# A change to a kernel

A Trainium2 kernel in raw Bass. Each change is traced through the code before it is run; then its result is given, and at the end why.

## The inputs

From the reference program:

~~~python
D_MODEL = 1024
BATCH = 1
SEQ = 512
DEPTH = 1
N_MEM = 256
D_MIX = D_MODEL
D_A = D_MIX // 4
D_B = D_MIX // 4
D_C = D_MIX // 2
H_A = 4
H_B = 4
H_C = 4
DH_A = D_A // H_A
DH_B = D_B // H_B
DH_C = D_C // H_C
CHUNK = 128
CONV_B = 31
CONV_C = 4
CONV_F = 3
N_XHEADS = 4
DH_X = D_MODEL // N_XHEADS
D_FF = ((8 * D_MODEL // 3 + 255) // 256) * 256
D_IN = 2 * D_A + 2 * D_B + 2 * D_C + 2 * H_C
RMS_EPS = 1e-6
LN_EPS = 1e-5
DEPTH_2 = 2
NSA_HEADS = 8
NSA_KV_GROUPS = 2
NSA_HPG = NSA_HEADS // NSA_KV_GROUPS
NSA_HEAD_DIM = 64
NSA_WIDTH = NSA_HEADS * NSA_HEAD_DIM
NSA_KV_WIDTH = NSA_KV_GROUPS * NSA_HEAD_DIM
NSA_N_KV = 6
CMP_BLOCK = 32
CMP_STRIDE = 16
SEL_BLOCK = 64
SEL_TOP_N = 16
WINDOW = 512
NSA_QBLOCK = 64
POOL_WINDOWS = (2, 4, 8, 16)
POOL_GROUPS = len(POOL_WINDOWS)
POOL_WIDTH = D_MODEL - NSA_WIDTH
POOL_GROUP_DIM = POOL_WIDTH // POOL_GROUPS
A_IN = NSA_WIDTH + NSA_N_KV * NSA_KV_WIDTH + 3 * NSA_HEADS + POOL_WIDTH
GLA_HEADS = 4
GLA_KEY_WIDTH = D_MODEL // 2
def setup_inputs(seed=0):
    out = dict(first_inputs(seed))
    for name, value in second_inputs(seed + 1).items():
        if name != "x":
            out[name + "_2"] = value
    return out
def setup_inputs(seed=0):
    import zlib
    import numpy as np
    out = dict(_drawn_inputs(seed))
    spreads = {}
    factors = {'b_igate': 64.0,
     'ln_a_g': 8.0,
     'ln_a_b': 8.0,
     'conv_b_b': 4.263,
     'gn_b_g': 8.0,
     'gn_b_b': 8.0,
     'conv_c_b': 3.972,
     'hn_c_g': 7.498,
     'skip_c': 8.0,
     'norm_x_g': 8.0,
     'norm_mem_g': 8.0,
     'norm_ffn_g': 4.052,
     'conv_f_b': 5.231,
     'a_cmp_pos_2': 7.066,
     'a_cmp_b1_2': 39.956,
     'c_gate_b_2': 5.258}
    for name, (base, spread) in spreads.items():
        noise = np.random.default_rng([zlib.crc32(name.encode()), seed]).standard_normal(out[name].shape)
        drawn = base * np.exp(spread * noise) if base else spread * noise
        out[name] = __import__('jax').numpy.asarray(drawn.astype(out[name].dtype))
    for name, factor in factors.items():
        out[name] = (out[name] * factor).astype(out[name].dtype)
    return out
~~~

## The kernel

This version passes the check below. Parts that the changes do not touch are left out, as marked.

~~~python
from contextlib import ExitStack
import numpy as np
import concourse.bass as bass
from concourse import mybir
F32 = mybir.dt.float32
F32R = mybir.dt.float32r
BF16 = mybir.dt.bfloat16
ACT = mybir.ActivationFunctionType
ALU = mybir.AluOpType
AX = mybir.AxisListType
P = 128
D = 1024
S = 512
# ... lines 14 to 32 left out
START, END = {}, {}
# ... lines 34 to 37 left out
N_TILES = _at
NORMS = ["mix", "mem", "xat", "ffn", "fin", "ln1a", "ln2a", "ln1b", "ln2b"]
LAYER_NORMS = NORMS[5:]
KEPT = ["ln1a", "ln2a", "ln1b"]
LATE = ["xat", "ffn", "fin"]
BEFORE_STAGE = {"mix": "mix_in", "xat": "xq", "ffn": "glu0", "fin": "nsa_in", "ln1a": "mlp_a", "ln2a": "gla_in",
# ... lines 44 to 80 left out
def weight_stream(i):
# ... lines 82 to 98 left out
    first = len(tiles)
# ... lines 100 to 103 left out
    memory = tiles[first:]
    for at, tile in zip(K_TILE + V_TILE, memory):
        tiles[first + at] = tile
# ... lines 107 to 220 left out
def memory_map(nc):
# ... lines 222 to 257 left out
    end = nc.sbuf_usable_end
# ... lines 259 to 264 left out
    assert e <= end, (e, end)
# ... lines 266 to 278 left out
    assert e <= end
# ... lines 280 to 286 left out
    assert e <= end, (e, end)
# ... lines 288 to 293 left out
    e = fill(arena, [("a_g", [S]), ("q_g", [4, S]), ("k_g", [4, S]), ("v_g", [TB, D]), ("gz", [S]), ("gt", [S]),
                     ("gb", [S]), ("decay", [4, 8]), ("ss_g", [TB]), ("rstd_g", [TB])])
    assert e <= end, (e, end)
    fill(y, [("att_g", [2, TB, P]), ("kd_tok", [2, TB, P]), ("kt_g", [4, S])])
# ... lines 298 to 307 left out
        self.misc = ctx.enter_context(nc.psum_tensor("misc", [P, 4, 512], F32))[:]
# ... lines 309 to 320 left out
    def sem(self, name):
        if name not in self.sems:
            self.sems[name] = self.ctx.enter_context(self.nc.semaphore(name))
        return self.sems[name]
# ... lines 325 to 332 left out
class Parts:
    def __init__(self, first, n, rest):
        self.first, self.n, self.rest = first, n, rest
    def __getitem__(self, at):
        rows, k = at
        return self.first[rows, k] if k < self.n else self.rest[rows, k]
class Own:
    def __init__(self, engine, sem, base=0):
        self.engine, self.sem, self.base, self.n = engine, sem, base, 0
# ... lines 342 to 350 left out
def blk(b, n=P):
    return slice(b * n, (b + 1) * n)
def bf(ap):
    return ap.bitcast(F32)
def tensor_program(pr, pe):
    nc, m, acc, misc, sem = pr.nc, pr.m, pr.acc, pr.misc, pr.sem
    mm, turn = nc.tensor.matmul, nc.tensor.transpose
# ... lines 358 to 378 left out
    def opening_of(t0, first_tile, hi, lo, high, ready, before, kc=KC, also=None, ready_before=None):
# ... lines 380 to 394 left out
    def pair_opening(t0, hi, lo, high, ready, before, alone, free, also=None):
# ... lines 396 to 419 left out
    def tokens(t0, width, hi, lo, blocks, ready=None, beside=None, banks=None):
        per = TILE // width
        tiles = KC // per
        for j in range(tiles):
            pe.wait_ge(sem("weights_split"), t0 + j + 1)
            w_hi, w_lo = (m[w][:, (t0 + j) % RING].rearrange("p k n -> p (k n)") for w in ("w_hi", "w_lo"))
            for b in range(blocks):
                per_bank = 512 // width
                first, final = b % per_bank == 0, b % per_bank == per_bank - 1
                if banks is None:
                    if j == 0 and first:
# ... lines 431 to 434 left out
                for i in range(per):
                    k = j * per + i
                    mm(out, hi[:, k, blk(b)], w_hi[:, blk(i, width)], start=k == 0 and first, stop=False)
# ... lines 438 to 447 left out
        before = chunks_before(norm)
# ... lines 449 to 474 left out
    def sum_features(name, part):
# ... lines 476 to 481 left out
        first = N_TILES if name == LAYER_NORMS[-1] else START[BEFORE_STAGE[name]]
        pe.wait_ge(sem("tile_out"), first)
        mm(misc[:, 0, :], ones, m["h"][:, KC - 1], start=False, stop=True).then_inc(sem("ln_mean"), 1)
        sum_squares(name)
        if first < N_TILES:
            idle_products(4, first % RING)
# ... lines 488 to 532 left out
        bank = pr.values_bank(j // 2)
# ... lines 534 to 612 left out
    for head in range(1, 4):
# ... lines 614 to 703 left out
    def glu_group(g, first=0):
        t0, n, before = START["glu%d" % g], GLU_GROUPS[g], sum(GLU_GROUPS[:g])
        for j in range(first, 2 * n):
# ... lines 707 to 716 left out
    def nsa_tile(j, after=None):
# ... lines 718 to 725 left out
    def compress(first):
        def after(k):
            for at in (first + 2 * k, first + 2 * k + 1):
# ... lines 729 to 797 left out
        bank = misc[:, 2 + tb % 2]
# ... lines 799 to 840 left out
    for g in (2, 3):
        pool_out(g)
    n_values(len(BATCHES) - 1)
    def nsa_opening():
        first = START["nsa_out"]
        slots = [(first + j) % RING for j in range(3)]
        for j in range(3):
            claim(first + j)
        for k in (4, 5, 6, 7, 0, 1, 2, 3):
            if k >= 4:
                pe.wait_ge(sem("pool_high"), k - 3)
            elif k == 0:
                pe.wait_ge(sem("n_y_high"), TB)
            for slot in slots:
                mm(acc[:, slot], m["w_hi"][:, slot, k], y_hi[:, k], start=k == 4, stop=False)
                mm(acc[:, slot], m["w_lo"][:, slot, k], y_hi[:, k], start=False, stop=False)
            if k >= 4:
                pe.wait_ge(sem("n_pool"), k - 3)
            elif k == 0:
                pe.wait_ge(sem("n_y"), TB)
            for slot in slots:
                last = mm(acc[:, slot], m["w_hi"][:, slot, k], y_lo[:, k], start=False, stop=k == 3)
                if k == 3:
                    last.then_inc(sem("tile_done"), 1)
    def normed_stage(name, norm):
        for c in range(3, KC):
            if c == HALF + 1:
                sum_features(norm, 0)
            dense(START[name] + c, (START[name] + c) % RING, y_hi, y_lo)
        sum_features(norm, 1)
    def mlp_group(name, g, norm, high, next_norm=None):
        t0 = g * 16 + START[name]
        opening(t0, START[name], norm)
        for j in range(3, 8):
            dense(t0 + j, (START[name] + j) % RING, x_hi, x_lo)
        opening_of(t0 + 8, START[name] + 8, y_hi, y_lo, high, "tile_out", g * 8, ready_before=t0)
        for c in range(3, KC):
            if next_norm and c == HALF + 1:
                sum_features(next_norm, 0)
            dense(t0 + 8 + c, (START[name] + 8 + c) % RING, y_hi, y_lo)
        if next_norm:
            sum_features(next_norm, 1)
    def mlp(name, norm, high, next_norm):
        with pe.Fori(0, GROUPS - 1) as g:
            mlp_group(name, g, norm, high)
        mlp_group(name, GROUPS - 1, norm, high, next_norm)
    nsa_opening()
    normed_stage("nsa_out", "ln1a")
    mlp("mlp_a", "ln1a", "mlp_a_high", "ln2a")
    stage("gla_in", x_hi, x_lo, 4, norm="ln2a")
    gate_w2 = pr.view("gate_w2").rearrange("p (h n) -> p h n", h=4)
    pe.wait_ge(sem("tile_out"), START["gla_in"] + 1)
    for head in range(4):
        mm(misc[:, head, :], gate_w2[0:16, head], m["a_g"][0:16], start=True, stop=True).then_inc(sem("gla_z"), 1)
        t = START["gla_in"] + 4 + head
        dense(t, t % RING, x_hi, x_lo)
    dense(START["gla_in"] + 8, START["gla_in"] % RING, x_hi, x_lo)
    def r_tile(c, beside=None):
        t = START["gla_in"] + 17 + c
        slot = t % RING
        out = acc[:, 1 - c % 2]
        pe.wait_ge(sem("weights_split"), t + 1)
        pe.wait_ge(sem("tile_out"), START["gla_in"] + (14, 17)[c] if c < 2 else t - 1)
        for k in range(KC):
            mm(out, m["w_hi"][:, slot, k], x_hi[:, k], start=k == 0, stop=False)
            mm(out, m["w_hi"][:, slot, k], x_lo[:, k], start=False, stop=False)
            last = mm(out, m["w_lo"][:, slot, k], x_hi[:, k], start=False, stop=k == KC - 1)
            if k == KC - 1:
                last.then_inc(sem("tile_done"), 1)
            if beside:
                beside(k)
    def gla_scores(head):
        pe.wait_ge(sem("gla_k"), 4)
        if head:
            pe.wait_ge(sem("gla_att"), 2 * head)
            pe.wait_ge(sem("gla_kd"), head)
        for n in range(8):
            last = mm(misc[blk(n % 2, 64), 0, blk(n // 2, 64)], m["kt_g"][:, head, blk(n, 64)],
                      m["q_g"][:, head, blk(n, 64)], start=True, stop=True)
        last.then_inc(sem("gla_scores"), 1)
# ... lines 921 to 938 stand in the diff
        return bank[:, blk(tb % 2, 256)]
    def gla_out(head):
        pe.wait_ge(sem("gla_att"), 2 * head + 2)
        if head == 3:
            pe.wait_ge(sem("gla_kd"), 4)
            pe.wait_ge(sem("gla_state"), 28)
        elif head:
            pe.wait_ge(sem("gla_scaled"), head)
        for tb in range(TB):
            mm(o_bank(head, tb), m["att_g"][:, head % 2, tb], m["v_g"][:, tb, blk(head, 256)], start=tb % 2 == 0, stop=False)
        for tb in range(TB):
            out = o_bank(head, tb)
            for n in (2 * tb, 2 * tb + 1):
                if n:
                    pe.wait_ge(sem("gla_state"), 7 * head + n)
                    last = mm(out[blk(n % 2, 64)], m["q_g"][:, head, blk(n, 64)], m["state"][:, head % 2, n - 1],
                              start=False, stop=tb % 2 == 1)
            last.then_inc(sem("gla_o"), 1)
    def gla_feature(head, e):
        pe.wait_ge(sem("gla_scaled"), head + 1)
        c = 2 * head + e
        if c in (0, 7):
            pe.wait_ge(sem("gla_att"), 8)
        else:
            pe.wait_ge(sem("gla_gained"), c)
        bank = misc[:, c // 7]
        for tb in range(TB):
            last = turn(bank[:, blk(tb)], m["y_tok"][:, tb, blk(e)], ident)
        last.then_inc(sem("gla_y_turned"), 1)
    def feature_beside(head, e, step):
        def beside(k):
            if k == step:
                gla_feature(head, e)
        return beside
# ... lines 973 to 993 stand in the diff
    r_tile(4)
    gla_out(3)
    r_tile(5)
    gla_feature(2, 0)
    r_tile(6, feature_beside(2, 1, 3))
    gla_feature(3, 0)
    r_tile(7, feature_beside(3, 1, 5))
    pe.wait_ge(sem("tile_out"), END["gla_in"] - 1)
    opening_of(START["gla_out"], START["gla_out"], y_hi, y_lo, "gla_high", "gla_y", 0)
    normed_stage("gla_out", "ln1b")
    mlp("mlp_b", "ln1b", "mlp_b_high", "ln2b")
def scalar_program(pr, act):
    nc, m, acc, misc, sem = pr.nc, pr.m, pr.acc, pr.misc, pr.sem
    f = nc.scalar.activation
    z = m["z"]
    own = Own(act, sem("act_step"))
    def out(t, slot, dst, func=ACT.Copy, src=None, **more):
        act.wait_ge(sem("tile_done"), t + 1)
        f(dst, acc[:, slot] if src is None else src, func, **more).then_inc(sem("tile_out"), 1)
    def out_wide(t, last, dst, func=ACT.Copy, src=None):
        act.wait_ge(sem("tile_done"), last + 1)
        f(dst, acc[:, t % RING] if src is None else src, func).then_inc(sem("tile_out"), 1)
    def rsqrt(dst, src, scale, eps, name):
        own.link(f(dst, src, ACT.Ln, bias=eps, scale=scale))
        f(dst, dst, ACT.Exp, scale=-0.5).then_inc(sem(name), 1)
    def square(name, k, src, n=S):
        if k >= 3:
            act.wait_ge(sem("norm_added"), chunks_before(name) + k - 1)
        dst = m["sq"][:, k % 2, 0:n] if k else pr.norm_banks(name, n)[0]
        f(dst, src[:, k], ACT.Square).then_inc(sem("norm_sq"), 1)
    def high_chunks(name, high, keep, chunks=range(KC + 1)):
        before = chunks_before(name)
        for k in chunks:
            if k < KC:
                act.wait_ge(sem("norm_scaled"), scaled_before(name) + k + 1)
                high(k)
            if k and keep:
                act.wait_ge(sem("norm_ready"), before + k)
                keep(k - 1)
    def logs():
        nc.scalar.preload_act_table_set("natural_log_exp_and_others")
    def rms_rstd(name, n=S):
        rstd, summed, _ = pr.norm_banks(name, n)
        act.wait_ge(sem("norm_summed"), NORMS.index(name) + 1)
        rsqrt(rstd, summed, 1.0 / D, RMS_EPS, "norm_rstd")
    def rms_high(name, hi, n=S, chunks=range(KC + 1)):
        banks = pr.norm_banks(name, n)[2]
        def high(k):
            f(hi[:, k], banks[k % 3], ACT.Copy).then_inc(sem("norm_high"), 1)
        high_chunks(name, high, None, chunks)
    def residual_rms(name, t0, gain):
        logs()
        for k in range(KC):
            act.wait_ge(sem("tile_out"), t0 + k + 1)
            if k >= 2:
                act.wait_ge(sem("norm_ready"), chunks_before(name) + k - 1)
            own.link(f(pr.late_bank(k), m["h"][:, k], ACT.Copy, scale=pr.col(gain, k)))
            f(m["x_hi"][:, k], pr.late_bank(k), ACT.Copy).then_inc(sem("norm_high"), 1)
            square(name, k, m["h"])
        act.wait_ge(sem("norm_summed"), NORMS.index(name) + 1)
        rsqrt(m["r_late"], pr.norm_banks(name)[1], 1.0 / D, RMS_EPS, "norm_rstd")
    def residual_ln(name, t0):
        logs()
        i = LAYER_NORMS.index(name)
        for k in range(HALF):
            act.wait_ge(sem("ln_centred"), HALF * i + k + 1)
            square(name, k, m["h"])
        for k in range(HALF, KC):
            act.wait_ge(sem("tile_out"), t0 + k + 1)
            square(name, k, m["h"])
        rstd, _, banks = pr.norm_banks(name)
        act.wait_ge(sem("ln_mean"), 2 * i + 2)
        act.wait_ge(sem("norm_added"), chunks_before(name) + KC - 1)
        f(m["sq"][:, 0], misc[:, 0, :], ACT.Square, scale=1.0 / D).then_inc(sem("ln_mean_sq"), 1)
        act.wait_ge(sem("ln_var"), i + 1)
        rsqrt(rstd, rstd, 1.0, LN_EPS, "norm_rstd")
        bias, at = name[:3] + "_b", KC * (name[3] == "b")
        alpha_b = m["alpha_b"][:, 16 * (name[2] == "2"):]
        def high(k):
            f(m["x_hi"][:, k], banks[k % 3], ACT.Identity, bias=pr.col(bias, at + k)).then_inc(sem("norm_high"), 1)
# ... lines 1074 to 1154 left out
        bank = acc[:, 3]
        f(bank, bank, ACT.Copy, scale=pr.col("hn_c_g", head)).then_inc(sem("cell_gained"), 1)
# ... lines 1157 to 1166 left out
    for head in range(1, 4):
# ... lines 1168 to 1230 left out
        t0, before = START["glu%d" % g], sum(GLU_GROUPS[:g])
# ... lines 1232 to 1352 left out
    def v_out(part):
        t = t0 + 9 + 4 * part
        for b in range(TB):
            if b < TB - 1:
                act.wait_ge(sem("gla_v"), (TB - 1) * part + b + 1)
                f(m["v_g"][:, b, blk(part, 512)], acc[:, (t + b) % RING], ACT.Copy).then_inc(sem("tile_out"), 1)
            else:
                out_wide(t + b, t + 3, m["v_g"][:, b, blk(part, 512)])
# ... lines 1361 to 1377 left out
    def gla_kd(head):
        act.wait_ge(sem("gla_turned"), head + 1)
        if head >= 2:
            act.wait_ge(sem("gla_update"), 7 * head - 7)
        f(m["kd_tok"][:, head % 2], misc[:, 3, :].rearrange("p (b n) -> p b n", b=TB), ACT.Copy).then_inc(sem("gla_kd"), 1)
    def o_bank(head, tb):
        bank = misc[:, 2 + tb // 2] if head == 3 else acc[:, 2 + tb // 2]
# ... lines 1385 to 1396 left out
    gla_kd(0)
    v_out(1)
    r_out(0)
    gla_kd(1)
    r_out(1)
    logs()
    gla_kd(2)
# ... lines 1404 to 1406 left out
    gla_kd(3)
# ... lines 1408 to 1414 left out
    def y_high(first, end):
        act.wait_ge(sem("gla_o"), 16)
        for c in range(first, end):
# ... lines 1418 to 1427 left out
def vector_program(pr, dve):
    nc, m, acc, misc, sem = pr.nc, pr.m, pr.acc, pr.misc, pr.sem
# ... lines 1430 to 1438 left out
        before = chunks_before(name)
# ... lines 1440 to 1448 left out
        before = chunks_before(name)
# ... lines 1450 to 1535 left out
    def take(t, slot, c, first=None):
        dve.wait_ge(sem("tile_out"), t)
        dve.wait_ge(sem("tile_done"), t + 1)
        if first is not None:
            own.link(v.tensor_tensor(first, acc[:, slot], h[:, c], ALU.add))
# ... lines 1541 to 1550 left out
    def stage_add(name):
        def add(k, first=None):
            t = START[name] + k
            take(t, t % RING, k, first)
# ... lines 1555 to 1580 left out
        before = own.n
# ... lines 1582 to 1607 left out
    for head in range(4):
# ... lines 1609 to 1611 left out
    before = own.n
# ... lines 1613 to 1642 left out
    before = own.n - TB
# ... lines 1644 to 1666 left out
        for sb, bank, at, counted in ((0, misc[:, 0], 0, 1), (1, misc[:, 1], 0, 2), (3, misc[:, 1], 3 * P, 2),
                                      (2, acc[:, 2], 0, 3)):
# ... lines 1669 to 1705 left out
        bank = acc[:, 3]
# ... lines 1707 to 1715 left out
    for head in range(1, 4):
# ... lines 1717 to 1778 left out
        t0, before = START["glu%d" % g], sum(GLU_GROUPS[:g])
# ... lines 1780 to 1928 left out
        for g in range(2):
            for i in range(heads):
                prob = m["p_n"][:, b % 3, g, i * n:(i + 1) * n]
                last = v.tensor_scalar(prob, prob, r[:, g, i:i + 1], None, ALU.mult)
            last.then_inc(sem("n_scaled"), 1)
    def n_low(tb):
        dve.wait_ge(sem("n_y_high"), tb + 1)
        v.tensor_tensor(m["y_lo"][:, 0:4, blk(tb)], misc[:, 2 + tb % 2].rearrange("p (j n) -> p j n", j=4),
                        bf(m["y_hi"][:, 0:4, blk(tb)]), ALU.subtract).then_inc(sem("n_y"), 1)
    pool_low(0)
    n_max(0)
    n_max(1)
    n_scale(0)
    dve.wait_ge(sem("cmp_turned"), 2)
    v.tensor_copy(m["pct"][:, 4:8], misc[:, 2, :].rearrange("p (j n) -> p j n", j=4)).then_inc(sem("cmp_pt"), 1)
    n_scale(1)
    pool_order = [(g, k) for g in (2, 3) for k in range(g + 4)]
    for b in range(len(BATCHES)):
        tb, br, c0, heads = BATCHES[b]
        n = heads * (tb + 1) * P
        if b == 0:
            n_max(2)
            pool_low(1)
        elif b < len(BATCHES) - 1:
            n_scale(b + 1)
        if b + 3 < len(BATCHES):
            n_max(b + 3)
        if b < len(pool_order):
            pool_step(*pool_order[b])
        if b and BATCHES[b - 1][0] < tb:
            n_low(tb - 1)
    for g in (2, 3):
        pool_low(g)
    n_low(TB - 1)
    residual_ln("ln1a", START["nsa_out"], stage_add("nsa_out"))
    def mlp(name, norm):
        def up(g):
            for j in range(8):
                t, slot = g * 16 + (START[name] + j), (START[name] + j) % RING
                dve.wait_ge(sem(name + "_relu"), g * 8 + (j + 1))
                v.tensor_tensor(acc[:, slot], acc[:, slot], z[:, slot], ALU.mult).then_inc(sem(name + "_product"), 1)
                dve.wait_ge(sem(name + "_high"), g * 8 + (j + 1))
                v.tensor_tensor(m["y_lo"][:, j], acc[:, slot], bf(m["y_hi"][:, j]), ALU.subtract)\
                    .then_inc(sem("tile_out"), 1)
        def down(g, c, first=None):
            take(g * 16 + (START[name] + 8 + c), (START[name] + 8 + c) % RING, c, first)
        with dve.Fori(0, GROUPS - 1) as g:
            up(g)
            for c in range(KC):
                down(g, c)
        up(GROUPS - 1)
        residual_ln(norm, START[name] + 16 * (GROUPS - 1) + 8, lambda c, first=None: down(GROUPS - 1, c, first))
    mlp("mlp_a", "ln2a")
    t0 = START["gla_in"]
    gz, gt, gb = m["gz"], m["gt"], m["gb"]
    own.mark(v.memset(m["att_g"], 0.0))
    per_chunk = gb.rearrange("p (n c) -> p n c", c=GLA_CHUNK)
    for head in range(4):
        dve.wait_ge(sem("gla_ln"), head + 1)
        own.link(v.scalar_tensor_tensor(gz, gz, 0.0, gt, ALU.min, ALU.subtract))
        v.tensor_tensor_scan(gb, pr.view("keep"), gz, 0.0, ALU.mult, ALU.add).then_inc(sem("gla_b"), 1)
        dve.wait_ge(sem("gla_exp"), 3 * head + 2)
        own.mark(v.tensor_tensor(m["kt_g"][:, head], m["k_g"][:, head], gt, ALU.mult))
        own.mark(v.scalar_tensor_tensor(m["q_g"][:, head], m["q_g"][:, head], float(P) ** -0.5, gz, ALU.mult, ALU.mult))
        own.settle()
        v.tensor_tensor(gz.rearrange("p (n c) -> p n c", c=GLA_CHUNK),
                        per_chunk[:, :, GLA_CHUNK - 1:].to_broadcast([P, 8, GLA_CHUNK]), per_chunk, ALU.subtract)\
            .then_inc(sem("gla_rest"), 1)
        dve.wait_ge(sem("gla_exp"), 3 * head + 3)
        v.tensor_tensor(m["k_g"][:, head], m["k_g"][:, head], gz, ALU.mult).then_inc(sem("gla_k"), 1)
    def gla_local(head):
        dve.wait_ge(sem("gla_scores"), head + 1)
        if head >= 2:
            dve.wait_ge(sem("gla_o"), 4 * head - 4)
        for odd in range(2):
            rows = blk(odd, 64)
            v.tensor_tensor(m["att_g"][rows, head % 2, :, blk(odd, 64)], misc[rows, 0, 0:256].rearrange("p (b n) -> p b n", b=TB),
                            pr.view("gla01")[rows].unsqueeze(1).to_broadcast([64, TB, GLA_CHUNK]), ALU.mult)\
                .then_inc(sem("gla_att"), 1)
    def gla_states(head, first, end):
        state = m["state"][:, head % 2]
# ... lines 2010 to 2016 stand in the diff
                dve.wait_ge(sem("gla_state"), i)
                v.scalar_tensor_tensor(state[:, n], state[:, n - 1], m["decay"][:, head, n:n + 1], update,
                                       ALU.mult, ALU.add).then_inc(sem("gla_state"), 1)
    def o_bank(head, tb):
        bank = misc[:, 2 + tb // 2] if head == 3 else acc[:, 2 + tb // 2]
        return bank[:, blk(tb % 2, 256)]
    def gla_scale(head):
        dve.wait_ge(sem("gla_rstd"), head + 1)
        if head:
            dve.wait_ge(sem("gla_y_turned"), 2 * head)
        for tb in range(TB):
            last = v.tensor_scalar(m["y_tok"][:, tb], o_bank(head, tb), m["rstd_g"][:, tb:tb + 1], None, ALU.mult)
            if tb < TB - 1:
                own.mark(last)
        last.then_inc(sem("gla_scaled"), 1)
    def gla_gain(c):
        dve.wait_ge(sem("gla_y_turned"), c + 1)
        dve.wait_ge(sem("tile_out"), t0 + 17 + c + 1)
        v.scalar_tensor_tensor(m["r_g"][c], misc[:, c // 7], pr.col("gla_g", c % 2), m["r_g"][c], ALU.mult, ALU.mult)\
            .then_inc(sem("gla_gained"), 1)
    gla_local(0)
    gla_states(0, 0, 7)
    gla_local(1)
    gla_states(1, 0, 7)
    gla_local(2)
    gla_states(2, 0, 2)
    gla_scale(0)
    gla_states(2, 2, 7)
    gla_local(3)
    gla_gain(0)
    gla_states(3, 0, 1)
    gla_gain(1)
    gla_states(3, 1, 2)
    gla_scale(1)
    gla_states(3, 2, 7)
    gla_gain(2)
    gla_gain(3)
    gla_scale(2)
    gla_gain(4)
    gla_gain(5)
    gla_scale(3)
    def y_low(first, end):
        for c in range(first, end):
            dve.wait_ge(sem("gla_high"), c + 1)
            v.tensor_tensor(m["y_lo"][:, c], m["r_g"][c], bf(m["y_hi"][:, c]), ALU.subtract).then_inc(sem("gla_y"), 1)
    y_low(0, 4)
    gla_gain(6)
    y_low(4, 6)
    gla_gain(7)
    y_low(6, KC)
    residual_ln("ln1b", START["gla_out"], stage_add("gla_out"))
    mlp("mlp_b", "ln2b")
def gpsimd_program(pr, pool):
    nc, m, sem = pr.nc, pr.m, pr.sem
    def split(slot, t, turn):
        pool.wait_ge(sem("weights_in%d" % slot), turn * 16)
        if not isinstance(t, int) or t >= RING:
            pool.wait_ge(sem("tile_done"), t - RING + 1)
        pool.sem_inc(sem("tile_claimed"), 1)
        hi = m["w_hi"][:, slot].rearrange("p k n -> p (k n)")
        nc.gpsimd.tensor_scalar(hi, m["raw"][:, slot], 1.0, 0.0, ALU.mult, ALU.add).then_inc(sem("weights_high"), 1)
        pool.wait_ge(sem("weights_high"), t + 1)
        nc.gpsimd.tensor_tensor(m["w_lo"][:, slot].rearrange("p k n -> p (k n)"), m["raw"][:, slot], bf(hi),
                                ALU.subtract).then_inc(sem("weights_split"), 1)
    for slot in range(RING):
        split(slot, slot, 1)
    with pool.Fori(1, N_TILES // RING) as r:
        for slot in range(RING):
            split(slot, r * RING + slot, r + 1)
    for slot in range(N_TILES % RING):
        split(slot, N_TILES // RING * RING + slot, N_TILES // RING + 1)
def sync_program(pr, sp):
    m, sem, dram = pr.m, pr.sem, pr.dram
    for half in range(2):
        k = blk(half, HALF)
        sp.dma_start(m["h"][:, k], dram["x"][:, k]).then_inc(sem("x_in%d" % half), 16)
    rounds = N_TILES // RING
    stream = dram["weights"][0:rounds * RING].rearrange("(r j) p n -> r j p n", j=RING)
    for slot in range(RING):
        sp.dma_start(m["raw"][:, slot], dram["weights"][slot]).then_inc(sem("weights_in%d" % slot), 16)
# ... lines 2097 to 2150 left out
~~~

## The check

Each version is built for the chip and then run in the instruction-level simulator with its race detector on. The run must end, and the outputs must be finite and agree with the reference within bounds. A version can fail by a data race, a semaphore race, a deadlock, NaN or inf, wrong values, a read of memory that it has not written, or a refusal by the build. The simulator fills memory that was never written with NaN and refuses most reads of bytes that still belong to an earlier tile.

## Change 1, to the kernel above

~~~diff
--- before.py
+++ after.py
@@ -921,18 +921,18 @@
         for tb in range(TB):
             last = turn(misc[:, 3, blk(tb)], m["k_g"][:, head, blk(tb)], ident)
         last.then_inc(sem("gla_turned"), 1)
-    def gla_updates(head):
+    def gla_updates(head, first, end):
+        pe.wait_ge(sem("gla_kd"), head + 1)
+        for n in range(first, end):
+            i = 7 * head + n
+            if i >= 4:
+                pe.wait_ge(sem("gla_state"), i - 3)
+            mm(misc[:, 1 + i % 2, blk(i % 4 // 2, 256)], m["kd_tok"][blk(n % 2, 64), head % 2, n // 2],
+               m["v_g"][blk(n % 2, 64), n // 2, blk(head, 256)], start=True, stop=True).then_inc(sem("gla_update"), 1)
+    def first_updates(head):
         def beside(k):
-            if k % 2 == 0:
-                return
-            if k == 1:
-                pe.wait_ge(sem("gla_kd"), head + 1)
-            for n in range(k - 1, min(k + 1, 7)):
-                i = 7 * head + n
-                if i >= 2:
-                    pe.wait_ge(sem("gla_state"), i - 1)
-                mm(misc[:, 1 + i % 2, 0:256], m["kd_tok"][blk(n % 2, 64), head % 2, n // 2],
-                   m["v_g"][blk(n % 2, 64), n // 2, blk(head, 256)], start=True, stop=True).then_inc(sem("gla_update"), 1)
+            if k == 3:
+                gla_updates(head, 0, 4)
         return beside
     def o_bank(head, tb):
         bank = misc[:, 2 + tb // 2] if head == 3 else acc[:, 2 + tb // 2]
@@ -973,21 +973,24 @@
     tokens(START["gla_in"] + 9, 512, x_hi, x_lo, TB, "gla_v")
     gla_scores(0)
     tokens(START["gla_in"] + 13, 512, x_hi, x_lo, TB, "gla_v")
-    r_tile(0, gla_updates(0))
+    r_tile(0, first_updates(0))
+    gla_updates(0, 4, 7)
     gla_scores(1)
-    r_tile(1, gla_updates(1))
+    r_tile(1, first_updates(1))
+    gla_updates(1, 4, 7)
     gla_out(0)
     gla_scores(2)
-    r_tile(2, gla_updates(2))
+    r_tile(2, first_updates(2))
+    gla_updates(2, 4, 7)
     gla_scores(3)
     gla_out(1)
     gla_feature(0, 0)
-    last_updates = gla_updates(3)
     def updates_and_feature(k):
-        if k == 2:
+        if k == 3:
+            gla_updates(3, 0, 4)
             gla_feature(0, 1)
-        last_updates(k)
     r_tile(3, updates_and_feature)
+    gla_updates(3, 4, 7)
     gla_feature(1, 0)
     gla_out(2)
     gla_feature(1, 1)
@@ -2010,7 +2013,7 @@
         for n in range(first, end):
             i = 7 * head + n
             dve.wait_ge(sem("gla_update"), i + 1)
-            update = misc[:, 1 + i % 2, 0:256]
+            update = misc[:, 1 + i % 2, blk(i % 4 // 2, 256)]
             if n == 0:
                 v.tensor_copy(state[:, 0], update).then_inc(sem("gla_state"), 1)
             else:
~~~

### Trace

1. The hunks, in order.
- Hunk 1: `gla_updates` becomes a plain loop over `range(first, end)`. Its destination moves from `misc[:, 1 + i % 2, 0:256]` to `misc[:, 1 + i % 2, blk(i % 4 // 2, 256)]`. The `gla_state` wait goes from `i - 1` (for i ≥ 2) to `i - 3` (for i ≥ 4). The `gla_kd` wait now stands at the head of every call. `first_updates` issues n = 0..3 at k = 3.
- Hunk 2: the tensor order. Each `r_tile(h)` carries four updates, and `gla_updates(h, 4, 7)` follows it. For head 3, `gla_feature(0, 1)` moves from k = 2 to k = 3, after updates 0..3.
- Hunk 3: the VectorE read `update` takes the same new column range.

2. Bank geometry. `misc` is `[P, 4, 512]` in F32, so `misc[:, j]` is 512 × 4 = 2048 bytes per partition. The Trainium skill, PSUM — Partial Sum Buffer, gives a bank as 2 KiB per partition. Each index j is therefore one bank's worth, and the two 256-column halves of `misc[:, 1]` share a bank. The slots by i:
- i = 0: bank 1, columns 0:256
- i = 1: bank 2, columns 0:256
- i = 2: bank 1, columns 256:512
- i = 3: bank 2, columns 256:512
- i = 4: bank 1, columns 0:256
- i = 13 (head 1, n = 6): 13 % 4 = 1, so bank 2, columns 0:256
- i = 27 (last): 27 % 4 = 3, so bank 2, columns 256:512

Writer and reader use the same expression of i, so the addresses agree. The stationary operand is 64 partitions × 128 columns, so each output spans 128 partitions × 256 columns, all four quadrants, inside one bank. The operand is legal.

3. Is a slot overwritten before it is read? Slot reuse has distance 4. Update i must follow the read of update i − 4, whose completion brings `gla_state` to (i − 4) + 1 = i − 3. The line `pe.wait_ge(sem("gla_state"), i - 3)` asks for exactly that: i = 4 waits for 1, i = 27 waits for 24. Byte reuse among the updates is closed.

4. Is the bank shared by two engines at once? In the passing code, update i waits for `gla_state` ≥ i − 1, meaning the read of update i − 2, the previous user of the same bank, has completed. VectorE could then only be reading i − 1, in the other bank.

In the changed code, head 0 at k = 3 runs as follows:
- PE passes `gla_kd` ≥ 1 and issues updates 0, 1, 2, 3 with no `gla_state` wait, since `i >= 4` is false.
- Update 0 completes and `gla_update` becomes 1.
- VectorE passes `dve.wait_ge(sem("gla_update"), i + 1)` and runs `v.tensor_copy(state[:, 0], update)` on bank 1, columns 0:256.
- Update 2 writes bank 1, columns 256:512, on all 128 partitions.

Nothing orders that write with that read. The read waits only for update 0, and update 2 waits for nothing from VectorE. The same skill page states that two engines on one bank × quadrant at once raise `PSUM_COLLISION`, that a different address in the same bank and quadrant still collides, and that guards go by bank, not by address. The pair (read 0, write 2) is an unordered bank conflict.

It repeats in every head. At i = 10 the write to bank 1 waits for `gla_state` ≥ 7 (read 6 done) while read 8 in bank 1 is free to run. At i = 27 the write to bank 2 waits for 24 while read 25 in bank 2 is unordered.

5. Does `start=True` in the other half damage data? It clears the written-bits of the whole bank, not the data. Each update is a single matmul with `start=True, stop=True`, so no group accumulates across the clear, and VectorE reads bytes that stay intact. No wrong value arises among the updates.

6. Row tiles. Operands sit at `blk(n % 2, 64)`, so even and odd n use different row tiles. Updates i and i + 2 share a bank and have the same parity of n within a head. Across a head boundary, i = 5 (n = 5, rows 64:128) and i = 7 (head 1, n = 0, rows 0:64) both write bank 2. Update 7 now waits for `gla_state` ≥ 4 only. It also waits for `gla_kd` ≥ 2, which follows `gla_turned` 2, raised by transposes issued after update 6. Matmuls complete in program order by the PSUM page, so update 5 has finished and this pair is closed.

7. New columns against other users. Columns 256:512 of banks 1 and 2 are new to the updates.
- `gla_out(3)` writes `misc[:, 2]` and `misc[:, 3]` after `pe.wait_ge(sem("gla_state"), 28)`, so all update reads are done.
- `gla_feature` uses `misc[:, c // 7]`, bank 1 only for c = 7. It waits `gla_scaled` ≥ 4, and `gla_scale(3)` follows reads that came after `gla_out(3)`.
- The gate products `misc[:, head, :]` are read in lines left out. The `gla_k` ≥ 4 wait in `gla_scores` precedes all updates, as before.
- `tokens` may use banks in lines left out, which are not judged.

8. Deadlock? The VectorE order is unchanged.
- Head 0: updates 4..6 wait for states 1..3, which need only updates 0..2.
- Head 2: PE issues i = 14..17 at k = 3, waiting for states up to 14, the end of head 1. Updates 18, 19, 20 wait for 15, 16, 17. State 17 is the read of i = 16 in `gla_states(2, 2, 7)`, behind `gla_scale(0)`. That needs `gla_rstd` 1, which follows `gla_out(0)`, already issued before `gla_scores(2)`. The passing code needed state 17 at i = 18 inside `r_tile(2)`, so the demand is now later and smaller.
- Head 3: i = 21..24 wait for up to 21, the end of head 2. `gla_feature(0, 1)` with c = 1 waits `gla_gained` ≥ 1; `gla_gain(0)` needs `gla_y_turned` 1 from `gla_feature(0, 0)`, already issued, and a `tile_out` count independent of `r_tile(3)`. `gla_gain(1)` needs `gla_y_turned` 2, raised at k = 3. Updates 25..27 wait for 22, 23, 24. State 24 lies behind `gla_scale(1)`, which needs `gla_y_turned` ≥ 2 and `gla_out(1)`, both issued earlier.

No cycle forms from the printed lines.

9. Semaphore counts. `gla_update` still rises 28 times in the order of i, so `act.wait_ge(sem("gla_update"), 7 * head - 7)` keeps its meaning. The repeated `gla_kd` wait is already met on the second call. `gla_feature(0, 1)` transposes into `misc[:, 0]` between groups of `acc`, one step later than before, with its waits intact.

10. Weighing. Values, counts and liveness hold. The one fault is in step 4: the guard shrank from bank level to byte level, and the missing order is present on every schedule from the first head on. The bytes are disjoint, so a detector that compared addresses alone would let the version through, but the check lists a PSUM bank conflict as a data race. The forecast is a data race on `misc[:, 1]`, between VectorE's read of update 0 and PE's write of update 2.

Verdict before the run: it fails with a data race (chance of passing: 10 in 100).

### Result

The version failed with a data race.

~~~text
PsumBankConflict: PSUM bank conflict (core 0): DVE READ(misc) and the earlier PE WRITE(misc) both use PSUM bank 5, partitions 0-31, and nothing orders them: the earlier instruction is PE instruction #6363 and engine DVE is only synchronized with PE instructions through #6361.
Prior Instruction I-10970 :  PE Matmult out=[dt.float32@misc_set+768:[[2048, 128], [1, 256]]] in=[dt.float32@v_g_133_set+1024:[[4096, 64], [1, 256]], dt.float32@kd_tok_141_set+128:[[1024, 64], [1, 128]]] start_tensor_calc=True stop_tensor_calc=True tile_size=(64, 128) tile_position=(0, 0)  update:S[gla_update]++1
Current Instruction I-3902 : DVE TensorCopy wait:S[gla_update]>=1 out=[dt.float32@state_143_set:[[3584, 128], [1, 256]]] in=[dt.float32@misc_set+512:[[2048, 128], [1, 256]]]  update:S[gla_state]++1
~~~

## Trying a fix

Step 4 found this: I-10970 (PE #6363) is update 2 at `misc_set+768`, I-3902 is read 0 at `misc_set+512`; both use PSUM bank 5, and `gla_update` ≥ 1 orders only #6361. A repair must order writes and reads per bank; batch handshakes keep four updates ungated inside.

~~~diff
--- before.py
+++ after.py
@@ -924,9 +924,8 @@
     def gla_updates(head, first, end):
         pe.wait_ge(sem("gla_kd"), head + 1)
+        if head or first:
+            pe.wait_ge(sem("gla_state"), 7 * head + first)
         for n in range(first, end):
-            i = 7 * head + n
-            if i >= 4:
-                pe.wait_ge(sem("gla_state"), i - 3)
-            mm(misc[:, 1 + i % 2, blk(i % 4 // 2, 256)], m["kd_tok"][blk(n % 2, 64), head % 2, n // 2],
+            mm(misc[:, 1 + n % 2, blk(n % 4 // 2, 256)], m["kd_tok"][blk(n % 2, 64), head % 2, n // 2],
                m["v_g"][blk(n % 2, 64), n // 2, blk(head, 256)], start=True, stop=True).then_inc(sem("gla_update"), 1)
     def first_updates(head):
@@ -2013,6 +2012,6 @@
         for n in range(first, end):
             i = 7 * head + n
-            dve.wait_ge(sem("gla_update"), i + 1)
-            update = misc[:, 1 + i % 2, blk(i % 4 // 2, 256)]
+            dve.wait_ge(sem("gla_update"), 7 * head + (4 if n < 4 else 7))
+            update = misc[:, 1 + n % 2, blk(n % 4 // 2, 256)]
             if n == 0:
                 v.tensor_copy(state[:, 0], update).then_inc(sem("gla_state"), 1)
~~~

Reads begin only after their batch of updates (0..3 or 4..6) is complete, and the next batch begins only after all those reads, so banks 1 and 2 of `misc` never serve both engines. Choosing the bank by n keeps each row tile in its own bank. The new risk is deadlock: head 2 waits for state 18 and head 3 for 25, below the 19 and 26 of the passing kernel, and no batch waits within itself. Chance of passing: 90 in 100.

The patched version passed the check.

The run confirms that the batch handshakes close the bank conflict in the simulator; the patched version was not run on a chip. They cure it with somewhat more order than the banks need: update 4 also waits for read 3, and read 5 for update 6, both in the other bank. Overlap of reads with their own batch is given up. Banks 1 and 2 of `misc` still serve both engines, but in turn. The try's argument against deadlock compares only PE's waits for `gla_state`, although VectorE's waits for `gla_update` rose too, and like step 8 it leans on left-out ScalarE lines; that the patched version ends is shown by the run. "four updates ungated inside" holds for n = 0..3; the second batch has three.

## Why change 1 failed

The rule comes from the Trainium skill, PSUM — Partial Sum Buffer: two engines must be kept apart by bank × quadrant, even on different addresses. Before the change, the PE wait for `gla_state` at `i - 1` held each write until the previous read of that bank had finished.

By that page, a chip would be harmed whenever the two accesses overlap: `PSUM_COLLISION`, status 1004, and mostly wrong read data (not run).

The trace in hindsight. Step 4 decided it. Three side remarks do not hold as written. Step 7 sets the reads that `gla_scale(3)` follows after `gla_out(3)`; the update reads, which its argument needs, come before the matmuls of `gla_out(3)`, which wait for `gla_state` ≥ 28, so its conclusion stands. Step 9 places `gla_feature(0, 1)` between groups of `acc`, but it issues at k = 3, inside the one group of `r_tile(3)` that runs from `start=k == 0` to `stop=k == KC - 1`. Step 10 says the check lists a PSUM bank conflict as a data race, but the printed check does not name it; only the result shows it. The trace's bank 1 is the index into `misc`, not the physical bank number. The result settles step 10's doubt: the detector tracks banks, not only addresses. Step 7 left `tokens` and the readers of the gate products unjudged, and step 8 rested on left-out ScalarE lines for `gla_rstd` and `tile_out`. The failing run stopped at the race, so it did not test that version's liveness and values. The patched version ran to its end with values within bounds, but under other waits.

To carry over. When a change packs several PE outputs into one PSUM bank and loosens the wait to the distance of byte reuse, check each write against every other engine's read or write of the same bank and quadrant, not only of the same columns.
